# A change to a kernel

A Trainium2 kernel in raw Bass. Each change is traced through the code before it is run; then its result is given, and at the end why.

## The inputs

From the reference program:

~~~python
D_MODEL = 2048
BATCH = 1
SEQ = 256
DEPTH = 1
POOL_WIDTH = D_MODEL // 2
POOL_WINDOWS = (2, 4, 8, 16)
N_POOL_GROUPS = len(POOL_WINDOWS)
POOL_GROUP = POOL_WIDTH // N_POOL_GROUPS
N_Q_HEADS = 16
N_KV_HEADS = 4
GROUP = N_Q_HEADS // N_KV_HEADS
HEAD_DIM = D_MODEL // N_Q_HEADS
NSA_WIDTH = N_Q_HEADS * HEAD_DIM
KV_WIDTH = N_KV_HEADS * HEAD_DIM
CMP_BLOCK = 32
CMP_STRIDE = 16
CMP_HIDDEN = 2 * HEAD_DIM
SEL_BLOCK = 64
N_SEL = 16
WINDOW = 512
Q_BLOCK = 128
ROPE_THETA = 10000.0
EPS = 1e-6
NEG = -1e30
FORCE = 1e6
N_BRANCHES = 2
IN_SPLITS = (POOL_WIDTH, POOL_WIDTH, NSA_WIDTH, KV_WIDTH, KV_WIDTH, KV_WIDTH, KV_WIDTH,
             KV_WIDTH, KV_WIDTH, NSA_WIDTH, 3 * N_Q_HEADS)
D_IN = sum(IN_SPLITS)
HEAD_DIM_2 = 128
N_HEADS_A = D_MODEL // 256
N_KV_A = max(1, N_HEADS_A // 4)
N_HEADS_B = D_MODEL // 256
GRID_W = 64
NA_ROWS = 8
NA_COLS = 16
ROPE_AXIS_DIM = HEAD_DIM_2 // 2
D_FF = -(-(8 * D_MODEL) // (3 * 256)) * 256
NORM_EPS = 1e-6
def setup_inputs(seed=0):
    out = dict(first_inputs(seed))
    for name, value in second_inputs(seed + 1).items():
        if name != "x":
            out[name + "_2"] = value
    return out
def setup_inputs(seed=0):
    import zlib
    import numpy as np
    out = dict(_drawn_inputs(seed))
    spreads = {}
    factors = {'cmp_pe_k': 8.0,
     'cmp_w1_k': 3.286,
     'cmp_w2_k': 3.148,
     'cmp_pe_v': 7.384,
     'b_merge': 8.0,
     'b_ada_2': 3.214,
     'norm1_w_2': 8.0,
     'q_norm_w_2': 8.0,
     'k_norm_w_2': 8.0,
     'nat_rpb_2': 8.0,
     'norm2_w_2': 3.652}
    for name, (base, spread) in spreads.items():
        noise = np.random.default_rng([zlib.crc32(name.encode()), seed]).standard_normal(out[name].shape)
        drawn = base * np.exp(spread * noise) if base else spread * noise
        out[name] = __import__('jax').numpy.asarray(drawn.astype(out[name].dtype))
    for name, factor in factors.items():
        out[name] = (out[name] * factor).astype(out[name].dtype)
    return out
~~~

## The kernel

This version passes the check below. Parts that the changes do not touch are left out, as marked.

~~~python
from contextlib import ExitStack, contextmanager
import numpy as np
import concourse.bass as bass
from concourse import mybir
ALU = mybir.AluOpType
ACT = mybir.ActivationFunctionType
AX = mybir.AxisListType
F32 = mybir.dt.float32
F32R = mybir.dt.float32r
P = 128
S = 256
TB = S // P
D = 2048
KT = D // P
NC = 512
TW = 1024
# ... lines 17 to 21 left out
HD = 128
# ... lines 23 to 26 left out
POOL_G = POOL_W // len(WINDOWS)
NQ, NKV = 16, 4
CMP_BLOCK, CMP_STRIDE = 32, 16
N_CMP = (S - CMP_BLOCK) // CMP_STRIDE + 1
CMP_ROWS = NKV * N_CMP
CMP_H = 2 * HD
GRID_W, NA_ROWS, NA_COLS = 64, 8, 16
ROWS = S // GRID_W
D_FF = -(-(8 * D) // (3 * 256)) * 256
FC = D_FF // NC
# ... lines 37 to 40 left out
T_K = D // 256
T_H = T_K // 2
T_Q = T_K // 4
# ... lines 44 to 50 left out
T0, N_TILES = {}, 0
for _name, _n in PHASES:
    T0[_name] = N_TILES
# ... lines 54 to 60 left out
G0, _g = {}, 0
for _name, _n in CHUNKS:
    G0[_name] = _g
# ... lines 64 to 72 left out
class At:
    def __init__(self, base, per=0, i=None):
        self.base, self.per, self.i = base, per, i
    def __add__(self, k):
        return At(self.base + k, self.per, self.i)
    @property
    def n(self):
        return self.base if self.i is None else self.per * self.i + self.base
    def slot(self, ring):
        assert self.per % ring == 0
        return self.base % ring
    def lap(self, ring, scale):
        c = (self.base // ring + 1) * scale
        return c if self.i is None else (self.per // ring * scale) * self.i + c
class Count:
    def __init__(self, sem):
        self.sem, self.n, self.local = sem, 0, 0
# ... lines 90 to 101 left out
def build(nc, t):
    ctx = ExitStack()
    with ctx:
        K = 1024
        top = [ctx.enter_context(nc.sbuf_tensor("arena", [P, 212800 // 4], F32))]
        base = nc.sbuf_base - 212800
        base = (base + 31) // 32 * 32
        limit = base + 212700
        def at(name, off, shape, dt=F32):
            size = int(np.prod(shape[1:])) * 4
            assert base + off + size <= limit, (name, off + size)
            return nc.alloc_sbuf_tensor_at(name, shape, dt, offset=base + off)
        def sem(name):
            return ctx.enter_context(nc.semaphore(name))
# ... lines 116 to 121 left out
        def const(name, shape):
            r = at(name, o[0], shape)
            o[0] += (int(np.prod(shape[1:])) * 4 + 31) // 32 * 32
            return r
        ident = const("ident", [P, P])
# ... lines 127 to 133 left out
        cvalid = const("cvalid", [P, TB, N_CMP])
        n1T = const("n1T", [P, KT])
        n1T_2 = const("n1T_2", [P, KT])
        n2T_2 = const("n2T_2", [P, KT])
        peT = const("peT", [P, 2, CMP_BLOCK])
        b_adaT = const("b_adaT", [P, N_ADA])
# ... lines 140 to 147 stand in the diff
        hss = const("hss", [P, TB, 5])
        sums = const("sums", [P, TB, 2, 4])
        inv_rms = const("inv_rms", [P, TB, 2])
        warm = const("warm", [P, 2])
        nmax = const("nmax", [P, 4])
        nms = const("nms", [P, 4])
# ... lines 154 to 160 left out
        ADA = 89 * K
# ... lines 162 to 167 left out
        g12 = at("g12", ADA, [P, 2, 4, NC])
        R = ADA + 20 * K
# ... lines 170 to 176 left out
        x1 = at("x1", R + 40 * K, [P, 4, TB, NC])
        fin1_b = at("fin1_b", R + 32 * K, [P, 4, NC])
        scale1_b = at("scale1_b", R + 16 * K, [P, 4, NC])
        shift1_b = at("shift1_b", R + 24 * K, [P, 4, NC])
        scale2_b = at("scale2_b", R + 8 * K, [P, 4, NC])
        shift2_b = at("shift2_b", R + 16 * K, [P, 4, NC])
        xw = at("xw", R + 56 * K, [P, 4, TB, NC])
        ya_hi = at("ya_hi", R, [P, 2, 4, S], F32R)
        yb_hi = at("yb_hi", R + 12 * K, [P, 2, 4, S], F32R)
        ya_lo = at("ya_lo", R + 56 * K, [P, 2, 4, S], F32R)
        yb_lo = at("yb_lo", R + 64 * K, [P, 2, 4, S], F32R)
# ... lines 188 to 193 stand in the diff
        SC = R + 72 * K
        xn = at("xn", SC, [P, 4, TB, NC])
        xt = at("xt", SC + 16 * K, [P, 2, NC])
        squares = at("squares", SC + 16 * K, [P, 2, NC])
        x0 = at("x0", R, [P, 4, TB, NC])
# ... lines 199 to 228 left out
        ps = ctx.enter_context(nc.psum_tensor("ps", [P, 8, NC], F32))
        def pair(g):
            k = g.slot(2)
            return ps[:, 2 * k:2 * k + 2, :]
        raw_landed = [sem(f"raw_landed{k}") for k in range(RING)]
        hi_done, lo_done, tile_used = sem("hi_done"), sem("lo_done"), sem("tile_used")
        acc_free = sem("acc_free")
        half_done, half_free = sem("half_done"), sem("half_free")
        t_done, t_free = sem("t_done"), sem("t_free")
# ... lines 238 to 243 left out
        xt_ready, t_hi = sem("xt_ready"), sem("t_hi")
        proj_in = sem("proj_in")
        dve_chain, act_chain = sem("dve_chain"), sem("act_chain")
# ... lines 247 to 251 left out
        gp_silu, y_pool_ready = sem("gp_silu"), sem("y_pool_ready")
        scale_in, x1_in, fin_in = sem("scale_in"), sem("x1_in"), sem("fin_in")
# ... lines 254 to 261 stand in the diff
        out_ready, out_done = sem("out_ready"), sem("out_done")
        hss_ready, hstd = sem("hss_ready"), sem("hstd")
# ... lines 264 to 295 left out
        TG, n = {}, 0
# ... lines 297 to 301 left out
        TH, n = {}, 0
# ... lines 303 to 309 left out
        CMP_COL = NC - 2 * HD // 8
# ... lines 311 to 343 left out
        def _(pool):
# ... lines 345 to 347 left out
            for dst, name in ((ident, "ident"), (n1T, "n1T")):
                pool.dma_start(dst[:], t[name]).then_inc(first_in, 16)
# ... lines 350 to 352 left out
            for dst, name in small:
                pool.dma_start(dst[:], t[name]).then_inc(consts_in, 16)
            assert len(small) == N_CONSTS
            pool.dma_start(cb[:], t["c"].partition_broadcast(P)).then_inc(c_in, 16)
            pool.dma_start(bias_c[:], t["b_merge"][0].partition_broadcast(P)).then_inc(bias_c_in, 16)
            wa = t["wa"]
            def load_ada(k):
                pool.wait_ge(ada_used, (k + (1 - ADA_RING)).n)
                pool.dma_start(ada[:, k.slot(ADA_RING), :], wa[k.n]).then_inc(ada_landed[k.slot(ADA_RING)], 16)
# ... lines 362 to 364 left out
            with pool.Fori(1, early) as i:
                for k in range(ADA_RING):
                    load_ada(At(k, ADA_RING, i))
            pool.wait_ge(kb_ready, 2)
            pool.dma_start(w2[:], t["w2"]).then_inc(w2_in, 16)
# ... lines 370 to 379 stand in the diff
                    load_ada(At(ADA0["nsa"] + ADA_RING + k, n, i))
# ... lines 381 to 386 stand in the diff
            pool.dma_start(scale_b[:], t["pool_scale"].partition_broadcast(P)).then_inc(scale_in, 16)
            pool.wait_ge(bias_c_in, 16 * 9)
            pool.dma_start(trig2[:], t["trig2"]).then_inc(trig2_in, 16)
            pool.dma_start(qkn[:], t["qkn"].partition_broadcast(P)).then_inc(trig2_in, 16)
            def gates_load(b, c, used):
                pool.wait_ge(gate_used, used)
                for w, dst in enumerate((ga, gb)):
                    pool.dma_start(dst[:], t["gates"][b, 2 * c + w]).then_inc(gates_back, 16)
# ... lines 395 to 403 left out
            for tb in range(TB):
                pool.dma_start(x1[:, :, tb, :], t["x"][tb * P:(tb + 1) * P, :].rearrange("p (c n) -> p c n", c=4))\
# ... lines 406 to 426 stand in the diff
                    if u:
                        pool.wait_ge(bias_used, u)
                    for half in range(2):
                        tr = 2 * tb + half
                        for h in range(4):
                            pool.dma_start(
                                na_bias[64 * half:64 * half + 64, h, :],
                                t["rpb"][4 * g + h, :, (ROWS - 1 - tr) * GRID_W:(2 * ROWS - 1 - tr) * GRID_W])\
# ... lines 435 to 437 left out
                        pool.wait_ge(gqa.y_done, len(gqa.units) * gqa.groups + 1)
                        gates_load(1, 0, 5)
# ... lines 440 to 453 stand in the diff
            chain = Count(act_chain)
            def link(ins):
                chain.on(ins)
                act.wait_ge(act_chain, chain.n)
            def split(k):
                act.wait_ge(raw_landed[k.slot(RING)], k.lap(RING, 16))
                if not (k.i is None and k.base < RING):
                    act.wait_ge(tile_used, (k + (1 - RING)).n)
                act.activation(w_hi[:, k.slot(RING), :], raw[:, k.slot(RING), :], ACT.Copy).then_inc(hi_done, 1)
            def steps(k, n, last=N_TILES):
                for j in range(n):
                    if (k + j).i is not None or (k + j).base + RING < last:
                        split(k + (j + RING))
            def t_copy(r, dst, src=None):
                act.wait_ge(t_done, (r + 1).n)
                act.activation(dst, ps[:, 4 + r.slot(2), :] if src is None else src, ACT.Copy).then_inc(t_free, 1)
# ... lines 470 to 473 left out
            def norm(n, x):
                stats(n, x)
                act.wait_ge(rstd_ready, n + 1)
                act.activation(xn[:, :, 1, :], x[:, :, 1, :], ACT.Copy, scale=rstd[:, 1:2]).then_inc(norm_x, 1)
            def modulated_hi(name):
                for r in range(8):
                    act.wait_ge(xt_ready, r + 1)
                    act.activation(a_hi[:, 2 * r:2 * r + 2, :], xt[:, r % 2, :], ACT.Copy).then_inc(t_hi, 1)
            def transposed_hi(r0, n, dst):
                for r in range(n):
                    act.wait_ge(t_done, r0 + r + 1)
# ... lines 485 to 540 left out
            def attention(a, i, g, tg, k, gc):
# ... lines 542 to 602 left out
                for j in range(nu + 1):
# ... lines 604 to 624 left out
                    if j:
# ... lines 626 to 634 left out
                        else:
                            act.wait_ge(a.pv_done, (u0 + j + 1).n)
                            dst = yb_hi if na_ else ya_hi
# ... lines 638 to 678 left out
            act.activation(kb_hi[:], kbf[:], ACT.Copy).then_inc(kb_hi_done, 1)
# ... lines 680 to 683 left out
            act.activation(kb_hi[:], kbf[:], ACT.Copy).then_inc(kb_hi_done, 1)
# ... lines 685 to 689 left out
            act.activation(gbT[:], pair(At(G0["gbr"]))[0:3 * NQ, 0, 0:S], ACT.Copy).then_inc(acc_free, 1)
# ... lines 691 to 696 left out
            act.activation(vc[:], ps[0:N_CMP, 5, :], ACT.Copy).then_inc(cmp_ready, 1)
# ... lines 698 to 703 left out
            act.activation(kcT[:], ps[:, 7, 0:CMP_ROWS], ACT.Copy).then_inc(cmp_ready, 1)
            act.wait_ge(cmp_ready, 2)
            act.sem_inc(gates_out, 16)
            with turns(act, nsa.groups, chain, len(nsa.units) + 2) as i:
# ... lines 708 to 713 stand in the diff
                act.wait_ge(po_done, r + 1)
                act.activation(poT[:, 2 * r:2 * r + 2, :], ps[:, r, :], ACT.Copy).then_inc(po_copied, 1)
            transposed_hi(TG["pool"], 4, lambda r: yp_hi[:, 2 * r:2 * r + 2, :])
            with act.Fori(0, 4) as i:
                steps(At(T0["merge1"], T_H + T_K, i), T_H + T_K)
            transposed_hi(TG["merged1"], 8, lambda r: a_hi[:, 2 * r:2 * r + 2, :])
            def out_chunks(phase, name, nxt):
                act.activation(warm[:], ident[:, 0:2], ACT.Sqrt)
                for c in range(4):
# ... lines 723 to 725 left out
                    if c < 3:
                        steps(At(T0[phase] + c * T_K + RING), T_K - RING)
                across(name, T0[nxt])
            out_chunks("out1", "norm2", "proj2")
            with act.Fori(1, C_IN2) as i:
                steps(At(T0["proj2"], T_K, i), T_K)
            for n, a in enumerate((gqa, gqa, na, na)):
# ... lines 733 to 761 stand in the diff
                act.wait_ge(x_sum, SUM0["tail"] + c + 1)
                for tb in range(TB):
# ... lines 764 to 770 left out
        def _(dve):
            chain = Count(dve_chain)
            def link(ins):
                chain.on(ins)
                dve.wait_ge(dve_chain, chain.n)
            def split(k):
                dve.wait_ge(hi_done, (k + 1).n)
                dve.tensor_tensor(w_lo[:, k.slot(RING), :], raw[:, k.slot(RING), :],
                                  w_hi[:, k.slot(RING), :].bitcast(F32), ALU.subtract).then_inc(lo_done, 1)
            def modulation(k, m):
                dve.wait_ge(ada_landed[k.slot(ADA_RING)], k.lap(ADA_RING, 16))
# ... lines 782 to 791 left out
            def steps(k, n, a=None, na_=0, m0=0):
                done = 0
                for j in range(n):
                    if (k + j).i is not None or (k + j).base + RING < N_TILES:
                        split(k + (j + RING))
                    while done * n < na_ * (j + 1) and done < na_:
                        modulation(a + done, m0 + done)
                        done += 1
# ... lines 800 to 843 left out
            def attention(a, i, g, k, gc, ada0=None, kept=None):
# ... lines 845 to 903 left out
                for j in range(nu + 1):
# ... lines 905 to 960 left out
                    if j:
# ... lines 962 to 964 left out
                        dst = {"nsa": (y_hi, y_lo), "gqa": (ya_hi, ya_lo), "na": (yb_hi, yb_lo)}[a.kind]
                        hi, lo = (d[:, i, h0:h0 + a.nh, tb * P:(tb + 1) * P] for d in dst)
                        if nsa_:
                            dve.wait_ge(a.pv_done, (u + 1 + 1).n)
                            gated = ot[:].rearrange("p (h s) -> p h s", h=2)
# ... lines 970 to 995 left out
            def block_sum(n, half):
                src = ckT[:, n].rearrange("p h (m l) -> p h m l", l=CMP_STRIDE)[:, :, half:half + N_CMP, :]
                ls = slice(half * CMP_STRIDE, (half + 1) * CMP_STRIDE)
                dst = kbf[:, ls, :].rearrange("p l (h m) -> p h m l", h=NKV)
# ... lines 1000 to 1036 left out
            dve.sem_inc(kc_roped, 1)
            with dve.Fori(0, 3) as i:
                a = At(ADA0["proj"] + 4 * n_ada, n_ada, i)
                steps(At(T0["qup"], 2 * T_K, i), 2 * T_K, a, n_ada)
                keep_modulation(a, n_ada, At(KEPT0["proj"] + 4, 1, i))
            def modulation_sums(k0, k1):
# ... lines 1043 to 1055 stand in the diff
                g = proj[:, 12 + c]
                chain.on(dve.tensor_tensor(g, g, scale_b[:, c].unsqueeze(1).to_broadcast([P, TB, NC]), ALU.mult))
            for c in range(2):
# ... lines 1059 to 1061 left out
                dve.tensor_tensor(g, ps[:, 2 * c:2 * c + 2, :], g, ALU.mult).then_inc(y_pool_ready, 1)
            transposed_lo(TG["pool"], TH["pool"], 4, lambda r: yp_hi[:, 2 * r:2 * r + 2, :],
                          lambda r: yp_lo[:, 2 * r:2 * r + 2, :])
            def merge(blk, c, k, g, n_b, ada=lambda part: ()):
# ... lines 1066 to 1068 left out
                dve.tensor_tensor(ga[:], pair(g), ga[:], ALU.mult).then_inc(acc_free, 1)
                steps(k + T_H, n_b, *ada(1))
                dve.wait_ge(tile_used, (k + (T_H + n_b)).n)
                dve.tensor_tensor(gb[:], pair(g + 1), gb[:], ALU.mult).then_inc(acc_free, 1)
                dve.wait_ge(acc_free, (g + 4).n)
                link(dve.tensor_tensor(ya[:, c], ga[:], gb[:], ALU.add))
                dve.sem_inc(gate_used, 1)
            with turns(dve, 2, chain, 2) as i:
                n = ADA_TURN["merge1"][0]
                per = T_H + T_K
# ... lines 1079 to 1162 left out
            def out1_sum(c, tb, g):
                w = slice(0, TB) if tb is None else slice(tb, tb + 1)
                x = x1[:, c, w]
                ins = dve.tensor_tensor(x, pair(g)[:, w], x, ALU.add)
# ... lines 1167 to 1175 left out
            for c in range(4):
# ... lines 1177 to 1179 left out
                if c:
                    if c == 1:
                        dve.wait_ge(rows_in, 32)
# ... lines 1183 to 1193 left out
            def copy_out(c, k, g):
                dve.wait_ge(tile_used, (k + T_K).n)
                dve.tensor_copy(proj[:, c], pair(g)).then_inc(acc_free, 1)
# ... lines 1197 to 1205 left out
            dve.sem_inc(proj_in, 1)
            dve.wait_ge(trig2_in, 32)
            for n, a in enumerate((gqa, gqa, na, na)):
# ... lines 1209 to 1216 stand in the diff
            dve.wait_ge(dve_chain, chain.n)
# ... lines 1218 to 1224 stand in the diff
                x, scaled = x1[:, c, w], gb[:, w]
                ins = dve.tensor_tensor(scaled, pair(g)[:, w], g12[:, 0, c, :].unsqueeze(1).to_broadcast([P, n, NC]), ALU.mult)
# ... lines 1227 to 1232 left out
                dve.sem_inc(x_sum, 1)
            def spread2(c):
                link(dve.tensor_tensor(xn[:, c], x1[:, c], both(scale2_b[:, c]), ALU.mult))
            for c in range(4):
# ... lines 1237 to 1239 left out
                if c:
                    if c == 1:
                        dve.wait_ge(rows_in, 64)
                    spread2(c - 1)
                if c < 3:
                    steps(At(k + RING), T_K - RING)
                    dve.wait_ge(tile_used, k + T_K)
                    out2_sum(c, None, g)
            def clear(n):
# ... lines 1249 to 1296 stand in the diff
                    if tb:
                        dve.wait_ge(tile_used, k + (c + 1) * T_Q)
                    else:
                        dve.wait_ge(block_done, BLOCK0["tail"] + c - 1)
                    link(dve.tensor_tensor(acc[:, c, tb], pair(At(g + c))[:, tb], g12[:, 1, c, :], ALU.mult))
                    link(dve.tensor_tensor(x1[:, c, tb], x1[:, c, tb], acc[:, c, tb], ALU.add))
                    dve.sem_inc(x_sum, 1)
            def finish(tb, c):
                dve.scalar_tensor_tensor(out=xn[:, c, tb, :], in0=x1[:, c, tb, :], scalar=inv_rms[:, tb, 0:1],
                                         in1=final_b[:, c], op0=ALU.mult, op1=ALU.mult).then_inc(out_ready, 1)
# ... lines 1307 to 1319 left out
        def _(pe):
            def tile(k, out, n, of, hi, lo, kts=2, rows=P, blocks=TB, width=NC):
                pe.wait_ge(lo_done, (k + 1).n)
                s = k.slot(RING)
                for q in range(kts):
                    cols = slice(q * width, (q + 1) * width)
                    m = n * kts + q
                    for tb in range(blocks):
                        o = out[0:rows, tb, 0:width]
                        pe.matmul(o, hi(m, tb), w_hi[:, s, cols], start=m == 0, stop=False)
                        pe.matmul(o, hi(m, tb), w_lo[:, s, cols], start=False, stop=False)
                        mm = pe.matmul(o, lo(m, tb), w_hi[:, s, cols], start=False, stop=m == of * kts - 1)
                mm.then_inc(tile_used, 1)
            def half_tile(k, out, n, of, hi, lo, tb):
                if tb == 0:
                    pe.wait_ge(lo_done, (k + 1).n)
                s = k.slot(RING)
                for q in range(2):
                    cols = slice(q * NC, (q + 1) * NC)
                    m = 2 * n + q
                    o = out[:, tb, :]
                    pe.matmul(o, hi(m, tb), w_hi[:, s, cols], start=m == 0, stop=False)
                    pe.matmul(o, hi(m, tb), w_lo[:, s, cols], start=False, stop=False)
                    mm = pe.matmul(o, lo(m, tb), w_hi[:, s, cols], start=False, stop=m == of * 2 - 1)
                return mm
            def gemm(k, g, hi, lo, tiles, **sizes):
                pe.wait_ge(acc_free, (g + 1).n)
                for j in range(tiles):
                    tile(k + j, pair(g), j, tiles, hi, lo, **sizes)
            def part(x):
                return lambda n, tb: x[:, n, tb * P:(tb + 1) * P]
# ... lines 1351 to 1376 left out
            ah, al = part(a_hi), part(a_lo)
            def across(name, kc, gc, ko):
# ... lines 1379 to 1388 left out
                for j in range(RING, T_K):
                    mm = half_tile(kc + j, pair(gc), j, T_K, ah, al, 0)
# ... lines 1391 to 1417 left out
            def attention(a, i, g, tg, k, gc):
# ... lines 1419 to 1480 left out
                for j in range(nu + 1):
                    if j < nu:
# ... lines 1483 to 1485 left out
                        for n, h in enumerate(range(h0, h0 + a.nh)):
# ... lines 1487 to 1492 left out
                            else:
                                mm = pe.matmul(score(n, S), lhs, kT[:, h if na_ else 0, :], start=True, stop=True)
# ... lines 1495 to 1511 left out
                    if j:
# ... lines 1513 to 1516 left out
                        for n in range(len(rounds)):
# ... lines 1518 to 1521 left out
                            if na_:
                                sb = rounds[n][0][1]
                                for h in range(4):
                                    v = proj[:, 7 + i, sb, h * HD:(h + 1) * HD]
                                    mm = pe.matmul(ps[:, 6, h * P:(h + 1) * P], v, pt[:, n % 2, h * P:(h + 1) * P],
                                                   start=n == 0 and h == 0, stop=last, skip_group_check=True)
                            else:
                                for m, (b, sb) in enumerate(rounds[n]):
                                    v = vg[:, sb, b, :] if nsa_ else proj[:, 2, sb, 256 + i * HD:256 + (i + 1) * HD]
                                    cols = slice(m * a.nh * P, (m + 1) * a.nh * P)
                                    mm = pe.matmul(ps[:, 6, 0:a.nh * P], v, pt[:, n % 2, cols],
# ... lines 1533 to 1575 left out
            for m in range(KT):
# ... lines 1577 to 1579 left out
                mm = pe.matmul(gate_rows, w_hi[:, s, cols], a_lo[:, m, :], start=False, stop=m == KT - 1)
            mm.then_inc(tile_used, 1)
# ... lines 1582 to 1591 left out
            for n in range(2):
                for h in range(NKV):
                    for f in range(2):
                        mm = pe.matmul(ps[0:N_CMP, 6 - n, h * HD:(h + 1) * HD],
                                       hdnT[:, n, f, h * N_CMP:(h + 1) * N_CMP], w2[:, n, f, :],
                                       start=f == 0, stop=f == 1)
                mm.then_inc(cmp_done, 1)
# ... lines 1599 to 1602 left out
            for h in range(NKV):
                ins = pe.transpose(ps[:, 7, h * N_CMP:(h + 1) * N_CMP], kcr[:, h, :], ident[0:N_CMP, 0:N_CMP])
            ins.then_inc(kcT_done, 1)
            pe.wait_ge(acc_free, G0["nsa"] + 2)
# ... lines 1607 to 1612 stand in the diff
            for ct in range(8):
                for tb in range(TB):
                    mm = pe.matmul(ps[:, ct // 2, (ct % 2) * S:(ct % 2 + 1) * S],
                                   proj[:, 10 + ct // 4, tb, (ct % 4) * P:(ct % 4 + 1) * P],
                                   band[:, ct // 2, tb, :], start=tb == 0, stop=tb == 1)
                if ct % 2:
                    mm.then_inc(po_done, 1)
            pe.wait_ge(po_copied, 4)
            for g in range(4):
                for tb in range(TB):
                    for kk in range(2):
                        mm = pe.matmul(ps[:, 2 * (g // 2) + tb, (g % 2) * POOL_G:(g % 2 + 1) * POOL_G],
                                       poT[:, 2 * g + kk, tb * P:(tb + 1) * P], mix[:, g, kk, :],
                                       start=kk == 0, stop=kk == 1)
                if g % 2:
                    mm.then_inc(z_done, 1)
# ... lines 1629 to 1641 left out
            with pe.Fori(0, C_IN2 // 2) as i:
                for c in (1, 2):
                    gemm(At(T0["proj2"] + c * T_K, 2 * T_K, i), At(G0["proj2"] + c, 2, i), ah, al, T_K)
            pe.wait_ge(proj_in, 1)
            for n, a in enumerate((gqa, gqa, na, na)):
                g = n % 2
                attention(a, g, At(g), At(TG[a.kind] + g * a.tg), At(T0["gates2"] + 2 * T_K * n),
# ... lines 1649 to 1654 stand in the diff
                g = At(G0["merge2"], 2, i)
                gemm(k, g, part4(ya_hi), part4(ya_lo), T_H)
                gemm(k + T_H, g + 1, part4(yb_hi), part4(yb_lo), T_H)
            pe.wait_ge(merged_ready, 2)
            turn_chunked("merged2", ya, 8, ah, al)
# ... lines 1660 to 1695 stand in the diff
                        mm.then_inc(block_done, 1)
def tiles(w):
    k, n = w.shape
# ... lines 1699 to 1701 left out
def constants():
# ... lines 1703 to 1709 left out
    row, col = (pos // GRID_W).astype(f), (pos % GRID_W).astype(f)
# ... lines 1711 to 1727 left out
def layout(v):
    w_in, w_in2 = v["w_in"][0], v["w_in_2"][0]
    at = {"u": 0, "gp": 1024, "q": 2048, "kc": 4096, "vc": 4608, "ks": 5120, "vs": 5632, "kw": 6144, "vw": 6656,
          "gn": 7168}
# ... lines 1732 to 1744 left out
    gate_up = per_chunk(v["w_ffn_gate_2"][0], v["w_ffn_up_2"][0]).reshape(FC, 2 * T_K, P, TW)
    down = np.stack([tiles(ffd[j * NC:(j + 1) * NC]) for j in range(FC)])
    ff = np.concatenate([gate_up[1:], down[:-1]], axis=1).reshape(-1, P, TW)
# ... lines 1748 to 1763 left out
    rows = rpb[:, NA_ROWS - ROWS:NA_ROWS + ROWS - 1]
# ... lines 1765 to 1780 left out
def kernel(**inputs):
    import concourse.bacc as bacc
    from concourse.bass_utils import run_bass_kernel_spmd
# ... lines 1784 to 1791 stand in the diff
    r = run_bass_kernel_spmd(nc, [{n + "_dram": a for n, a in arrays.items()}], core_ids=[0])
    return r.results[0]["out_dram"].reshape(1, S, D)
~~~

## The check

Each version is built for the chip and then run in the instruction-level simulator with its race detector on. The run must end, and the outputs must be finite and agree with the reference within bounds. A version can fail by a data race, a semaphore race, a deadlock, NaN or inf, wrong values, a read of memory that it has not written, or a refusal by the build. The simulator fills memory that was never written with NaN and refuses most reads of bytes that still belong to an earlier tile.

## Change 1, to the kernel above

~~~diff
--- before.py
+++ after.py
@@ -140,8 +140,7 @@
         mod_part = const("mod_part", [P, 18])
         mod2 = const("mod2", [P, 2 * N_ADA])
         mod = const("mod", [P, N_ADA])
-        scale1 = const("scale1", [P, KT])
-        scale2 = const("scale2", [P, KT])
+        rowsT = const("rowsT", [4 * KT, P])
         ssq = const("ssq", [P, TB])
         rstd = const("rstd", [P, TB])
         gates = const("gates", [P, TB, 3 * NQ])
@@ -188,6 +187,8 @@
         f_hi = at("f_hi", R, [P, 4, S], F32R)
         f_lo = at("f_lo", R + 4 * K, [P, 4, S], F32R)
         acc = at("acc", R + 8 * K, [P, 4, TB, NC])
+        f2_hi = at("f2_hi", R + 56 * K, [P, 4, S], F32R)
+        f2_lo = at("f2_lo", R + 60 * K, [P, 4, S], F32R)
         f_silu = at("f_silu", R + 24 * K, [P, TB, NC])
         f_act = at("f_act", R + 28 * K, [P, TB, NC])
         final_b = at("final_b", R + 32 * K, [P, 4, NC])
@@ -254,8 +255,8 @@
         gate_sum, gates_out, gates_back = sem("gate_sum"), sem("gates_out"), sem("gates_back")
         bias_c_in, gate_used, trig2_in = sem("bias_c_in"), sem("gate_used"), sem("trig2_in")
         merged_ready = sem("merged_ready")
-        mod1_ready, rows_out, rows_in = sem("mod1_ready"), sem("rows_out"), sem("rows_in")
-        mod_ready, g_out, g_in = sem("mod_ready"), sem("g_out"), sem("g_in")
+        mod_ready, rows_turned, rows_ready = sem("mod_ready"), sem("rows_turned"), sem("rows_ready")
+        rows_out, rows_in, g_in = sem("rows_out"), sem("rows_in"), sem("g_in")
         block_done, x_sum, xw_ready, sq_done = sem("block_done"), sem("x_sum"), sem("xw_ready"), sem("sq_done")
         var_ready, std_ready, xn_ready = sem("var_ready"), sem("std_ready"), sem("xn_ready")
         act_ready = sem("act_ready")
@@ -370,10 +371,12 @@
             with pool.Fori(early, ADA0["nsa"] // ADA_RING + 1) as i:
                 for k in range(ADA_RING):
                     load_ada(At(k, ADA_RING, i))
-            pool.wait_ge(mod1_ready, 1)
-            for n, src in enumerate((scale1[:], mod[:, 0:KT])):
-                pool.dma_start(t["norm_rows"][0, n].rearrange("(k p) -> p k", p=P), src,
-                               allow_slow_non_contiguous=True).then_inc(rows_out, 16)
+            def rows_store(n, a, b):
+                pool.wait_ge(rows_ready, n)
+                pool.dma_start(t["rows"][a:b].rearrange("a (k p) -> (a k) p", p=P), rowsT[0:(b - a) * KT, :])\
+                    .then_inc(rows_out, 16)
+            def row(n):
+                return t["rows"][n].rearrange("(c n) -> c n", c=4).partition_broadcast(P)
             n = ADA_TURN["nsa"][0]
             with pool.Fori(0, nsa.groups) as i:
                 for k in range(n):
@@ -381,6 +384,7 @@
                 for c in range(2):
                     pool.wait_ge(gate_sum, 2 * i + c + 1)
                     pool.dma_start(bias_c[:], t["b_merge"][2 * i + c + 1].partition_broadcast(P)).then_inc(bias_c_in, 16)
+            rows_store(1, 0, 2)
             pool.wait_ge(nsa.y_done, len(nsa.units) * nsa.groups + 1)
             pool.dma_start(band[:], t["band"]).then_inc(band_in, 16)
             pool.dma_start(mix[:], t["mix"]).then_inc(band_in, 16)
@@ -406,21 +410,13 @@
                     .then_inc(x1_in, 16)
             pool.wait_ge(tile_used, T0["out1"])
             pool.dma_start(fin1_b[:], t["final_norm_w"].partition_broadcast(P)).then_inc(fin_in, 16)
-            pool.wait_ge(rows_out, 32)
-            for n, dst in enumerate((scale1_b, shift1_b)):
-                pool.dma_start(dst[:], t["norm_rows"][0, n].rearrange("(c n) -> c n", c=4).partition_broadcast(P))\
-                    .then_inc(rows_in, 16)
+            pool.wait_ge(rows_out, 16)
+            for dst, n in ((scale1_b, 1), (shift1_b, 0)):
+                pool.dma_start(dst[:], row(n)).then_inc(rows_in, 16)
             with pool.Fori((ADA0["proj2"] + ADA_RING) // ADA_RING, 2 * N_ADA // ADA_RING) as i:
                 for k in range(ADA_RING):
                     load_ada(At(k, ADA_RING, i))
-            pool.wait_ge(mod_ready, 1)
-            for n, src in enumerate((scale2[:], mod[:, 3 * KT:4 * KT])):
-                pool.dma_start(t["norm_rows"][1, n].rearrange("(k p) -> p k", p=P), src,
-                               allow_slow_non_contiguous=True).then_inc(rows_out, 16)
-            for n, part in enumerate((2, 5)):
-                pool.dma_start(t["g_rows"][n].rearrange("(k p) -> p k", p=P), mod[:, part * KT:(part + 1) * KT],
-                               allow_slow_non_contiguous=True)\
-                    .then_inc(g_out, 16)
+            pool.wait_ge(mod_ready, 2)
             for g in range(2):
                 for tb in range(TB):
                     u = TB * g + tb
@@ -440,14 +436,14 @@
             pool.wait_ge(gates_out, 16 * 17)
             for c in range(1, 4):
                 gates_load(1, c, 4 + c + 1)
-            pool.wait_ge(g_out, 32)
+            rows_store(2, 2, 6)
+            pool.wait_ge(rows_out, 32)
             pool.wait_ge(na.y_done, TB * na.groups + 1)
-            pool.dma_start(g12[:], t["g_rows"].rearrange("a (c n) -> a c n", c=4).partition_broadcast(P)).then_inc(g_in, 16)
+            for n, part in enumerate((2, 5)):
+                pool.dma_start(g12[:, n], row(part)).then_inc(g_in, 16)
             pool.wait_ge(tile_used, T0["out2"])
-            pool.wait_ge(rows_out, 64)
-            for n, dst in enumerate((scale2_b, shift2_b)):
-                pool.dma_start(dst[:], t["norm_rows"][1, n].rearrange("(c n) -> c n", c=4).partition_broadcast(P))\
-                    .then_inc(rows_in, 16)
+            for dst, n in ((scale2_b, 4), (shift2_b, 3)):
+                pool.dma_start(dst[:], row(n)).then_inc(rows_in, 16)
             pool.dma_start(final_b[:], t["final_w"].partition_broadcast(P)).then_inc(fin_in, 16)
         @block.scalar
         def _(act):
@@ -708,6 +704,12 @@
                 attention(nsa, i, At(0, 1, i), At(TG["nsa"], nsa.tg, i), At(T0["nsa"], 3 * T_K, i),
                           At(G0["nsa"], 3, i))
             act.wait_ge(gates_out, 16 * 9)
+            def rows_copy(n, rows):
+                act.wait_ge(rows_turned, n)
+                if n > 1:
+                    act.wait_ge(rows_out, 16 * (n - 1))
+                act.activation(rowsT[0:rows, :], ps[0:rows, 7, 0:P], ACT.Copy).then_inc(rows_ready, 1)
+            rows_copy(1, 2 * KT)
             for c in range(2):
                 act.activation(proj[:, 12 + c], proj[:, 12 + c], ACT.Silu).then_inc(gp_silu, 1)
             for r in range(4):
@@ -733,29 +735,38 @@
                 g = n % 2
                 attention(a, g, At(g), At(TG[a.kind] + g * a.tg), At(T0["gates2"] + 2 * T_K * n),
                           At(G0["gates2"] + 2 * n))
+                if n == 1:
+                    rows_copy(2, 4 * KT)
             with act.Fori(0, 4) as i:
                 steps(At(T0["merge2"], 2 * T_H, i), 2 * T_H)
             transposed_hi(TG["merged2"], 8, lambda r: a_hi[:, 2 * r:2 * r + 2, :])
             out_chunks("out2", "norm3", "ff_first")
-            def gate_up(k, g, j, begun=False):
-                if not begun:
-                    steps(k, T_K)
-                act.wait_ge(act_ready, j)
+            def act_hi(j, dst):
+                for r in range(2):
+                    tr = At(TG["ff"] + r + 2 * j.base, 2 * j.per, j.i)
+                    act.wait_ge(t_done, (tr + 1).n)
+                    act.activation(dst[:, 2 * r:2 * r + 2, :], ps[:, 4 + tr.slot(2), :], ACT.Copy).then_inc(t_hi, 1)
+            def gate_silu(g, j):
+                act.wait_ge(act_ready, j.n)
                 act.wait_ge(acc_free, (g + 2).n)
                 act.activation(f_silu[:], pair(g), ACT.Silu).then_inc(acc_free, 1)
+            per = 2 * T_K + 4 * T_Q
+            def ff_chunk(k, g, j):
+                steps(k, 2)
+                act_hi(j + -1, f_hi)
+                steps(k + 2, T_K - 2)
+                gate_silu(g, j)
                 steps(k + T_K, T_K)
-            def act_hi(j):
-                for r in range(2):
-                    tr = At(TG["ff"] + r, 2, j) if not isinstance(j, int) else At(TG["ff"] + r + 2 * j)
-                    act.wait_ge(t_done, (tr + 1).n)
-                    act.activation(f_hi[:, 2 * r:2 * r + 2, :], ps[:, 4 + tr.slot(2), :], ACT.Copy).then_inc(t_hi, 1)
-            gate_up(At(T0["ff_first"]), At(G0["ff_first"]), 0, True)
-            act_hi(0)
-            with act.Fori(1, FC) as j:
-                per = 2 * T_K + 4 * T_Q
-                gate_up(At(T0["ff"] - per, per, j), At(G0["ff"] - 6, 6, j), j)
+            gate_silu(At(G0["ff_first"]), At(0))
+            steps(At(T0["ff_first"] + T_K), T_K)
+            with act.Fori(1, FC - 1) as j:
+                ff_chunk(At(T0["ff"] - per, per, j), At(G0["ff"] - 6, 6, j), At(0, 1, j))
                 steps(At(T0["ff"] - per + 2 * T_K, per, j), 4 * T_Q)
-                act_hi(j)
+            k = At(T0["ff"] + (FC - 2) * per)
+            ff_chunk(k, At(G0["ff"] + (FC - 2) * 6), At(FC - 1))
+            steps(k + 2 * T_K, 2 * T_Q)
+            act_hi(At(FC - 1), f2_hi)
+            steps(k + (2 * T_K + 2 * T_Q), 2 * T_Q)
             steps(At(T0["ff_last"]), 4 * T_Q)
             act.activation(warm[:], ident[:, 0:2], ACT.Sqrt)
             for c in range(2):
@@ -1043,13 +1054,13 @@
                 halves = mod2[:, 2 * k0:2 * k1].rearrange("p (n h) -> p n h", h=2)
                 link(dve.tensor_tensor(mod[:, k0:k1], halves[:, :, 0], halves[:, :, 1], ALU.add))
                 link(dve.tensor_tensor(mod[:, k0:k1], mod[:, k0:k1], b_adaT[:, k0:k1], ALU.add))
-            modulation_sums(0, 2 * KT)
-            link(dve.scalar_tensor_tensor(out=scale1[:], in0=mod[:, KT:2 * KT], scalar=1.0, in1=n1T_2[:],
-                                          op0=ALU.add, op1=ALU.mult))
-            dve.sem_inc(mod1_ready, 1)
             with turns(dve, nsa.groups, chain, CH_NSA) as i:
                 attention(nsa, i, At(0, 1, i), At(T0["nsa"], 3 * T_K, i), At(G0["nsa"], 3, i),
                           At(ADA0["nsa"], ADA_TURN["nsa"][0], i), At(KEPT0["nsa"], 1, i))
+            modulation_sums(0, 2 * KT)
+            link(dve.scalar_tensor_tensor(out=mod[:, KT:2 * KT], in0=mod[:, KT:2 * KT], scalar=1.0, in1=n1T_2[:],
+                                          op0=ALU.add, op1=ALU.mult))
+            dve.sem_inc(mod_ready, 1)
             dve.wait_ge(gp_silu, 2)
             dve.wait_ge(scale_in, 16)
             for c in range(2):
@@ -1209,8 +1220,8 @@
                 attention(a, n % 2, At(n % 2), At(T0["gates2"] + 2 * T_K * n), At(G0["gates2"] + 2 * n))
                 if n == 0:
                     modulation_sums(2 * KT, N_ADA)
-                    link(dve.scalar_tensor_tensor(out=scale2[:], in0=mod[:, 4 * KT:5 * KT], scalar=1.0, in1=n2T_2[:],
-                                                  op0=ALU.add, op1=ALU.mult))
+                    part = mod[:, 4 * KT:5 * KT]
+                    link(dve.scalar_tensor_tensor(out=part, in0=part, scalar=1.0, in1=n2T_2[:], op0=ALU.add, op1=ALU.mult))
                     dve.sem_inc(mod_ready, 1)
             with turns(dve, 4, chain, 1) as i:
                 merge(1, i, At(T0["merge2"], 2 * T_H, i), At(G0["merge2"], 2, i), T_H)
@@ -1218,7 +1229,7 @@
             dve.sem_inc(merged_ready, 1)
             transposed_lo(TG["merged2"], TH["merged2"], 8, lambda r: a_hi[:, 2 * r:2 * r + 2, :],
                           lambda r: a_lo[:, 2 * r:2 * r + 2, :])
-            dve.wait_ge(g_in, 16)
+            dve.wait_ge(g_in, 32)
             def out2_sum(c, tb, g):
                 w = slice(0, TB) if tb is None else slice(tb, tb + 1)
                 n = w.stop - w.start
@@ -1249,48 +1260,67 @@
                 chain.on(dve.memset(acc[:, n], 0.0))
             across("norm3", k, g, T0["ff_first"], lambda tb: out2_sum(3, tb, g), spread2, clear)
             dve.wait_ge(dve_chain, chain.n)
-            def gate_up(k, g, j, begun=0):
-                steps(k + begun, 2 * T_K - begun)
+            per = 2 * T_K + 4 * T_Q
+            def act_lo(j, hi, lo):
+                for r in range(2):
+                    tr = At(TG["ff"] + r + 2 * j.base, 2 * j.per, j.i)
+                    h = At(TH["ff"] + r + 2 * j.base, 2 * j.per, j.i)
+                    dve.wait_ge(t_hi, (h + 1).n)
+                    dve.tensor_tensor(lo[:, 2 * r:2 * r + 2, :], ps[:, 4 + tr.slot(2), :],
+                                      hi[:, 2 * r:2 * r + 2, :].bitcast(F32), ALU.subtract).then_inc(t_free, 1)
+            def gated(k, g):
                 dve.wait_ge(acc_free, (g + 3).n)
                 dve.wait_ge(tile_used, (k + 2 * T_K).n)
                 dve.tensor_tensor(f_act[:], pair(g + 1), f_silu[:], ALU.mult).then_inc(acc_free, 1)
                 dve.wait_ge(acc_free, (g + 4).n)
                 dve.sem_inc(act_ready, 1)
-            def down(k, g):
-                for c in range(4):
+            def ff_chunk(k, g, j):
+                steps(k, 2)
+                act_lo(j + -1, f_hi, f_lo)
+                steps(k + 2, 2 * T_K - 2)
+                gated(k, g)
+            def down(k, g, c0, c1):
+                for c in range(c0, c1):
                     steps(k + c * T_Q, T_Q)
                     dve.wait_ge(tile_used, (k + (c + 1) * T_Q).n)
                     dve.tensor_tensor(acc[:, c], pair(g + c), acc[:, c], ALU.add).then_inc(acc_free, 1)
-            def act_lo(j):
-                for r in range(2):
-                    tr = At(TG["ff"] + r, 2, j) if not isinstance(j, int) else At(TG["ff"] + r + 2 * j)
-                    h = At(TH["ff"] + r, 2, j) if not isinstance(j, int) else At(TH["ff"] + r + 2 * j)
-                    dve.wait_ge(t_hi, (h + 1).n)
-                    dve.tensor_tensor(f_lo[:, 2 * r:2 * r + 2, :], ps[:, 4 + tr.slot(2), :],
-                                      f_hi[:, 2 * r:2 * r + 2, :].bitcast(F32), ALU.subtract).then_inc(t_free, 1)
-            gate_up(At(T0["ff_first"]), At(G0["ff_first"]), 0, T_K)
-            act_lo(0)
-            with dve.Fori(1, FC) as j:
-                per = 2 * T_K + 4 * T_Q
-                gate_up(At(T0["ff"] - per, per, j), At(G0["ff"] - 6, 6, j), j)
-                down(At(T0["ff"] - per + 2 * T_K, per, j), At(G0["ff"] - 6 + 2, 6, j))
-                act_lo(j)
+            k = At(T0["ff_first"])
+            steps(k + T_K, T_K)
+            gated(k, At(G0["ff_first"]))
+            with dve.Fori(1, FC - 1) as j:
+                k, g = At(T0["ff"] - per, per, j), At(G0["ff"] - 6, 6, j)
+                ff_chunk(k, g, At(0, 1, j))
+                down(k + 2 * T_K, g + 2, 0, 4)
+            k, g = At(T0["ff"] + (FC - 2) * per), At(G0["ff"] + (FC - 2) * 6)
+            ff_chunk(k, g, At(FC - 1))
+            down(k + 2 * T_K, g + 2, 0, 2)
+            act_lo(At(FC - 1), f2_hi, f2_lo)
+            down(k + 2 * T_K, g + 2, 2, 4)
             dve.wait_ge(fin_in, 32)
             k, g = T0["ff_last"], G0["ff_last"]
             def g2(c, n=TB):
                 return g12[:, 1, c, :].unsqueeze(1).to_broadcast([P, n, NC])
-            for n in range(2):
-                c = 2 + n
-                steps(At(k + 2 * n), 1)
-                link(dve.tensor_tensor(acc[:, c], acc[:, c], g2(c), ALU.mult))
-                steps(At(k + 2 * n + 1), 1)
-                link(dve.tensor_tensor(x1[:, c], x1[:, c], acc[:, c], ALU.add))
-            for c in range(2):
+            def early_sum(c, part):
+                if part == 0:
+                    link(dve.tensor_tensor(acc[:, c], acc[:, c], g2(c), ALU.mult))
+                else:
+                    link(dve.tensor_tensor(x1[:, c], x1[:, c], acc[:, c], ALU.add))
+            def hand_back(c):
                 dve.wait_ge(tile_used, k + (c + 1) * T_Q)
                 dve.tensor_tensor(acc[:, c], pair(At(g + c)), acc[:, c], ALU.add).then_inc(acc_free, 1)
+            early_sum(2, 0)
+            early_sum(2, 1)
+            steps(At(k), 1)
+            early_sum(3, 0)
+            steps(At(k + 1), 1)
+            hand_back(0)
+            early_sum(3, 1)
+            steps(At(k + 2), 2)
+            hand_back(1)
+            for c in range(2):
                 dve.wait_ge(acc_free, g + c + 3)
-                link(dve.tensor_tensor(acc[:, c], acc[:, c], g2(c), ALU.mult))
-                link(dve.tensor_tensor(x1[:, c], x1[:, c], acc[:, c], ALU.add))
+                early_sum(c, 0)
+                early_sum(c, 1)
                 dve.sem_inc(x_sum, 1)
             def last_sums(tb):
                 for c in range(2, 4):
@@ -1607,6 +1637,10 @@
             with pe.Fori(0, nsa.groups) as i:
                 attention(nsa, i, At(0, 1, i), At(TG["nsa"], nsa.tg, i), At(T0["nsa"], 3 * T_K, i),
                           At(G0["nsa"], 3, i))
+            def rows_turn(n, k0, k1):
+                pe.wait_ge(mod_ready, n)
+                pe.transpose(ps[0:k1 - k0, 7, 0:P], mod[:, k0:k1], ident[:, :]).then_inc(rows_turned, 1)
+            rows_turn(1, 0, 2 * KT)
             pe.wait_ge(nsa.y_done, len(nsa.units) * nsa.groups + 1)
             pe.wait_ge(acc_free, G0["merge1"] + 2)
             pe.wait_ge(band_in, 32)
@@ -1649,6 +1683,8 @@
                           At(G0["gates2"] + 2 * n))
                 if g:
                     pe.wait_ge(a.y_done, len(a.units) * a.groups + 1)
+                if n == 1:
+                    rows_turn(2, 2 * KT, 6 * KT)
             pe.wait_ge(acc_free, G0["merge2"] + 2)
             with pe.Fori(0, 4) as i:
                 k = At(T0["merge2"], 2 * T_H, i)
@@ -1660,36 +1696,46 @@
             for c in range(1, 3):
                 gemm(At(T0["out2"] + c * T_K), At(G0["out2"] + c), ah, al, T_K)
             across("norm3", At(T0["out2"] + 3 * T_K), At(G0["out2"] + 3), At(T0["ff_first"]))
+            per = 2 * T_K + 4 * T_Q
             def turn_act(j):
-                pe.wait_ge(act_ready, j + 1)
+                pe.wait_ge(act_ready, (j + 1).n)
                 for r in range(2):
-                    tr = At(TG["ff"] + r, 2, j) if not isinstance(j, int) else At(TG["ff"] + r + 2 * j)
+                    tr = At(TG["ff"] + r + 2 * j.base, 2 * j.per, j.i)
                     ins = turn(tr, [f_act[:, tb, (2 * r + k) * P:(2 * r + k + 1) * P] for k in range(2) for tb in range(TB)])
                     ins.then_inc(t_done, 1)
-            def down(k, g):
-                for c in range(4):
-                    gemm(k + c * T_Q, g + c, part(f_hi), part(f_lo), T_Q)
+            def act_in(j):
+                pe.wait_ge(t_free, At(TG["ff"] + 2 + 2 * (j.base + 1), 2 * j.per, j.i).n)
+            def down(k, g, c0, c1, hi, lo):
+                for c in range(c0, c1):
+                    gemm(k + c * T_Q, g + c, hi, lo, T_Q)
+            def ff_chunk(k, g, j):
+                pe.wait_ge(acc_free, (g + 1).n)
+                for n in range(2):
+                    tile(k + n, pair(g), n, T_K, ah, al)
+                turn_act(j + -1)
+                for n in range(2, T_K):
+                    tile(k + n, pair(g), n, T_K, ah, al)
+                gemm(k + T_K, g + 1, ah, al, T_K)
+                act_in(j + -1)
             gemm(At(T0["ff_first"] + T_K), At(G0["ff_first"] + 1), ah, al, T_K)
-            turn_act(0)
-            with pe.Fori(1, FC) as j:
-                per = 2 * T_K + 4 * T_Q
-                k = At(T0["ff"] - per, per, j)
-                g = At(G0["ff"] - 6, 6, j)
-                gemm(k, g, ah, al, T_K)
-                gemm(k + T_K, g + 1, ah, al, T_K)
-                pe.wait_ge(t_free, (At(TG["ff"], 2, j) + 2).n)
-                down(k + 2 * T_K, g + 2)
-                turn_act(j)
-            pe.wait_ge(t_free, TG["ff"] + 2 * FC + 2)
+            with pe.Fori(1, FC - 1) as j:
+                k, g = At(T0["ff"] - per, per, j), At(G0["ff"] - 6, 6, j)
+                ff_chunk(k, g, At(0, 1, j))
+                down(k + 2 * T_K, g + 2, 0, 4, part(f_hi), part(f_lo))
+            k, g = At(T0["ff"] + (FC - 2) * per), At(G0["ff"] + (FC - 2) * 6)
+            ff_chunk(k, g, At(FC - 1))
+            down(k + 2 * T_K, g + 2, 0, 2, part(f_hi), part(f_lo))
+            turn_act(At(FC - 1))
+            down(k + 2 * T_K, g + 2, 2, 4, part(f_hi), part(f_lo))
+            act_in(At(FC - 1))
             k, g = At(T0["ff_last"]), At(G0["ff_last"])
-            for c in range(2):
-                gemm(k + c * T_Q, g + c, part(f_hi), part(f_lo), T_Q)
+            down(k, g, 0, 2, part(f2_hi), part(f2_lo))
             for tb in range(TB):
                 for c in range(2, 4):
                     if tb == 0:
                         pe.wait_ge(acc_free, (g + (c + 1)).n)
                     for j in range(T_Q):
-                        mm = half_tile(k + (c * T_Q + j), pair(g + c), j, T_Q, part(f_hi), part(f_lo), tb)
+                        mm = half_tile(k + (c * T_Q + j), pair(g + c), j, T_Q, part(f2_hi), part(f2_lo), tb)
                         if tb:
                             mm.then_inc(tile_used, 1)
                     if tb == 0:
@@ -1784,8 +1830,7 @@
     arrays = {n: np.ascontiguousarray(a) for n, a in layout({n: np.asarray(a) for n, a in inputs.items()}).items()}
     nc = bacc.Bacc("TRN2", target_bir_lowering=False, num_devices=1)
     t = {n: nc.dram_tensor(n + "_dram", a.shape, F32, kind="ExternalInput").ap() for n, a in arrays.items()}
-    t["g_rows"] = nc.dram_tensor("g_rows", [2, D], F32).ap()
-    t["norm_rows"] = nc.dram_tensor("norm_rows", [2, 2, D], F32).ap()
+    t["rows"] = nc.dram_tensor("rows", [6, D], F32).ap()
     t["gates"] = nc.dram_tensor("gates_spill", [2, 8, P, TB, NC], F32).ap()
     t["out"] = nc.dram_tensor("out_dram", [S, D], F32, kind="ExternalOutput").ap()
     build(nc, t)
~~~

### Trace

1. The diff, in order:
- consts: `scale1` and `scale2` go, `rowsT` [64, 128] comes.
- SBUF: `f2_hi` and `f2_lo` at R+56K and R+60K.
- semaphores: `mod_ready`, `rows_turned`, `rows_ready`, `rows_out`, `rows_in`, `g_in`.
- Pool: `rows_store(1, 0, 2)`, `rows_store(2, 2, 6)`, loads through `row(n)`, and `mod_ready` awaited at 2.
- ACT: `rows_copy` out of PSUM bank 7; `act_hi` moved into the next feed-forward chunk; last chunk unrolled.
- DVE: `modulation_sums(0, 2*KT)` moved behind NSA; in-place scale rows; `act_lo` moved; tail order changed around `early_sum` and `hand_back`.
- PE: two `rows_turn`, the moved `turn_act`, `f2` for the last down product.
- DRAM: one `rows` tensor [6, 2048].

2. Space and shape. Constants lose 2 x 64 bytes and gain 512, a small growth. Each `f2` buffer is 4 x 256 x 4 = 4096 bytes, so the pair ends at R+64K. `x1` ends at R+56K and `xn` starts at R+72K. Of the placements printed, the overlap is with `xw` and `ya_lo`. `ya_lo` is last read in merge2. The printed tail writes `xn` through `finish`; the ACT lines of the tail are partly left out. No printed line touches `xw` there.

3. Row layout. `mod[p, a*16+k]` holds row a, element k*128+p. Its transpose puts that at partition a*16+k, column p, and "a (k p) -> (a k) p" stores it there. The first call covers columns 0:32 into rows 0:2; the second covers 32:96, 64 partitions, into rows 2:6. Readers take scale 1 and 4, shift 0 and 3, gates 2 and 5. These match the removed slices. The operand is 128 partitions with a 128 x 128 identity, fp32 out, which is legal on TensorE.

4. Is `rowsT` overwritten while stored? The second `rows_copy` waits `rows_out` 16. Pool waits 16 before reading rows 0 and 1, and 32 before rows 2 to 5. `g_in` now needs 32 for two DMAs and DVE waits 32. `mod_ready` is 1 after NSA and 2 after the first GQA group. These close.

5. Bank 7. `rows_turn(1)` waits for DVE past its whole NSA attention. The later PE phase waits `po_copied` 4, raised by ACT behind the copy; ACT is strict FIFO. `rows_turn(2)` follows the `y_done` wait. For the following NA group the score waits are left out; its operands pass through ACT's copies behind `rows_copy(2)` if `t_copy` serves there, which the printed lines neither confirm nor refute.

6. Feed-forward counts, with T_K = 8, T_Q = 2, FC = 11, per = 24. Trip j=1: k = T0["ff"], g = G0["ff"]; `turn_act(j + -1)` waits `act_ready` 1, raised by `gated` for ff_first. Its tr is TG+r. `act_in` waits TG+4, the old value. Trip j=5: `act_ready` 5, tr = TG+8+r. Last, j=10: k offset 216 = 9 x 24, g offset 54; `turn_act(At(10))` waits `act_ready` 11, and there are 1+9+1 increments. Final `act_in` waits TG+24 = TG+2*FC+2.

7. Could moving the turn deadlock? PE runs tiles 0 and 1, ACT's `steps(k, 2)` waits for exactly those, then `act_hi` waits the turn. DVE splits two, then `act_lo`. PE tile 2 has its split from the previous lap. In the last chunk ACT takes 4 steps, `act_hi` and 4 more, matching PE's two down products on each side. No cycle appears.

8. Overwrites. `f_hi` for j-1 is written after `t_done`, which follows down j-2 in PE order. `f_act` is rewritten after `tile_used` k+16, behind the turn. `f_silu` waits `act_ready` j. The last activation goes to `f2`, so down 2 and 3 still read `f_hi` unharmed.

9. DVE tail. Now `early_sum(2, 0)` comes right after `down(k + 2 * T_K, g + 2, 2, 4)` and `dve.wait_ge(fin_in, 32)`. It reads and writes `acc[:, 2]`. The writer is the down line for c=2, `.then_inc(acc_free, 1)`. Which wait covers it? With G the index of ff_last, c=2 has index G-2 and c=3 has G-1. Release of index x brings `acc_free` to x+3, so c=2 is finished at G+1.

10. Before the change, `steps(At(k), 1)` came first. Its split waits `hi_done` of tile k+RING; ACT raised that after `tile_used` k+1; PE's first ff_last product waits `acc_free` G+1. That chain proves c=2 finished. The second step, through `tile_used` at least k+2, preceded the x1 sum, and the third, k+3, preceded `acc[:, 3]` by way of G+2.

11. After the change none of that stands before `early_sum(2, 0)`. Waits between writer and reader: two `hi_done` waits and `tile_used` for c=3's tiles. The c=3 product waits `acc_free` (G-1)+1 = G, which is c=1's release. The `lo_done` needed by those tiles comes from splits issued before c=2's add. `fin_in` hangs on `tile_used` T0["out2"], long past. So no wait reaches G+1.

12. Does issue order close it? Two splits and c=3's add stand between. The Trainium skill's VectorE page says the DRAIN does not make a same-engine read-after-write safe, and that the compiler treats one as needing a semaphore; it also measured one intervening op removing the stale read. Values could therefore come out right, while no semaphore edge exists. The surrounding code puts a wait before such reads: the one after `clear`, every `link`.

13. `acc[:, 3]`: `early_sum(3, 0)` follows links on operations issued after c=3's add, so in-order completion covers it. `hand_back(0)` and `hand_back(1)` read chunks whose releases G-1 and G were awaited by PE before tiles DVE has seen. PE's c=2 start needs G+3, given by `hand_back(0)`. These close.

14. Weighing: layout, counts, banks and waits hold on the printed lines, and no deadlock is found. The one unordered pair is DVE's add into `acc[:, 2]` and `early_sum(2, 0)`, present on every schedule. The forecast is a report from the race detector there, tempered by the three intervening instructions if the detector credits them.

Verdict before the run: it fails with a data race (chance of passing: 40 in 100).

### Result

The version failed with a data race.

~~~text
RaceCondition: Single-core race (core 0)
READ(acc_114) without proper synchronization with prior op WRITE(acc_114) which is DVE instruction #1909, but this READ is only synchronized with DVE instructions through #1904.
Prior Instruction I-5207 : DVE TensorTensor wait:S[tile_used]>=759 out=[dt.float32@acc_114_set+2048:[[4096, 128], [1, 1024]]] in=[dt.float32@ps_set:[[4096, 128], [1, 1024]], dt.float32@acc_114_set+2048:[[4096, 128], [1, 1024]]] op=AluOpType.add  update:S[acc_free]++1
Current Instruction I-5215 : DVE TensorTensor wait:S[fin_in]>=32 out=[dt.float32@acc_114_set+2048:[[4096, 128], [1, 1024]]] in=[dt.float32@acc_114_set+2048:[[4096, 128], [1, 1024]], dt.float32@g12_93_set+3072:[[4096, 128], [0, 2], [1, 512]]] op=AluOpType.mult  update:S[dve_chain]++1
~~~

## Trying a fix

Steps 9 to 11 found this fault: I-5207, DVE #1909, is the `down` add into `acc[:, 2]` (offset 2048), and I-5215 is `early_sum(2, 0)`, covered only through #1904. A repair needs an `acc_free` wait there; g + 2 also covers `acc[:, 3]`.

~~~diff
--- before.py
+++ after.py
@@ -1309,4 +1309,5 @@
                 dve.wait_ge(tile_used, k + (c + 1) * T_Q)
                 dve.tensor_tensor(acc[:, c], pair(At(g + c)), acc[:, c], ALU.add).then_inc(acc_free, 1)
+            dve.wait_ge(acc_free, g + 2)
             early_sum(2, 0)
             early_sum(2, 1)
~~~

The adds for c=2 and c=3 raise `acc_free` to g + 1 and g + 2, so the wait covers both before `early_sum(2, 0)` reads. Both increments are issued ahead of it, and PE needs nothing from later DVE lines to feed them, so no deadlock follows. The next release, in `hand_back(0)`, comes after the wait. What remains is a fault hidden later in the reordered tail or in the final values; none shows on the printed lines. Chance of passing: 88 in 100.

The patched version passed the check.

The run confirms that the wait clears the reported race and leaves values and ends intact in the simulator; the patched version was not run on a chip. It cures the fault with a real completion edge. By the counts of step 9, g + 1 would do for `acc[:, 2]`; g + 2 also holds `early_sum(2, 0)` behind chunk 3's add, whose result it does not read. An `acc_free` wait is not the only possible repair: by the chain of step 10, `steps(At(k), 1)` placed before `early_sum(2, 0)` would carry the proof too; that was not run. The reordered tail otherwise stays, and the check asks for no other change.

## Why change 1 failed

The rule, from the message: DVE program order alone does not order a read after an earlier DVE write; a wait that proves the write complete, or an explicit drain, must stand between them. Before the change, `steps(At(k + 2 * n), 1)` carried that proof, and the reordering moved it behind the read. Given the VectorE page's measurement that step 12 cites, likely only the checker objects; a chip was not run.

The trace in hindsight. The forecast was right. Steps 9 to 11 decided it and hold, as does step 12's count of three intervening DVE operations. Step 5 left the bank 7 waits before the NA scores open, and step 2 left the tail's use of `xw` open on left-out lines; step 7 took a ring longer than two tiles from an unprinted value. The patched version passed, which settles these for the simulator. Step 13 named no second fault, and the run shows none.

To carry over. When work on VectorE is reordered, find for each read of data that an earlier VectorE instruction wrote the wait that proves that write complete, and check whether a step moved behind the read was what carried that proof.
